# A change to a kernel

A Trainium2 kernel in raw Bass. Each change is traced through the code before it is run; then its result is given, and at the end why.

## The inputs

From the reference program:

~~~python
D_MODEL = 1024
BATCH = 1
SEQ = 256
DEPTH = 2
HEAD_DIM = 64
BLOCK = 128
A_HEADS = 8
A_KV_HEADS = 2
WINDOW = 128
B_HEADS = 8
FOX_BIAS_INIT = 3.0
C_HEADS = 8
IDX_HEADS = 4
IDX_DIM = 64
DSA_TOPK_MAX = 256
D_HEADS = 8
MLA_Q_RANK = 256
MLA_KV_RANK = 128
MLA_NOPE = 64
MLA_ROPE = 32
MLA_V = 64
ROPE_THETA = 10000.0
N_EXPERTS = 16
N_GROUPS = 4
EXPERTS_PER_GROUP = N_EXPERTS // N_GROUPS
TOPK_GROUPS = 1
TOPK_EXPERTS = 2
D_FF_EXPERT = 512
LN_EPS = 1e-5
RMS_EPS = 1e-6
ALPHA = (2 * DEPTH) ** 0.25
BETA = (8 * DEPTH) ** -0.25
N_EVEN = (DEPTH + 1) // 2
N_ODD = DEPTH // 2
MIX_WIDTH = A_HEADS * HEAD_DIM + B_HEADS * HEAD_DIM
EVEN_SIZES = (A_HEADS * HEAD_DIM, A_KV_HEADS * HEAD_DIM, A_KV_HEADS * HEAD_DIM,
              B_HEADS * HEAD_DIM, B_HEADS * HEAD_DIM, B_HEADS * HEAD_DIM, B_HEADS)
EVEN_VALUE_SLOTS = (2, 5)
ODD_VALUE_SLOTS = (2,)
N_SUB = 3
HALF_STEP = 0.5
D_FF = 2816
CONV_WIDTH = 4
EPS = 1e-6
LRU_WIDTH = D_MODEL
LRU_HEADS = 8
LRU_C = 8.0
def setup_inputs(seed=0):
    out = dict(first_inputs(seed))
    for name, value in second_inputs(seed + 1).items():
        if name != "x":
            out[name + "_2"] = value
    return out
def setup_inputs(seed=0):
    import zlib
    import numpy as np
    out = dict(_drawn_inputs(seed))
    spreads = {}
    factors = {'even_b_f': 40.008,
     'even_sinks': 2.713,
     'odd_q_norm': 8.0,
     'odd_kv_norm': 8.0,
     'lru_ba_2': 8.0,
     'lru_bx_2': 8.0,
     'ssd_conv_b_2': 3.327,
     'ssd_d_2': 3.231,
     'mlstm_conv_b_2': 2.97,
     'mlstm_norm_g_2': 2.886,
     'mlstm_skip_2': 4.309}
    for name, (base, spread) in spreads.items():
        noise = np.random.default_rng([zlib.crc32(name.encode()), seed]).standard_normal(out[name].shape)
        drawn = base * np.exp(spread * noise) if base else spread * noise
        out[name] = jnp.asarray(drawn.astype(out[name].dtype))
    for name, factor in factors.items():
        out[name] = (out[name] * factor).astype(out[name].dtype)
    return out
~~~

## The kernel

This version passes the check below. Parts that the changes do not touch are left out, as marked.

~~~python
from contextlib import ExitStack
import numpy as np
import concourse.bass as bass
from concourse import mybir
ALU = mybir.AluOpType
ACT = mybir.ActivationFunctionType
F32 = mybir.dt.float32
F32R = mybir.dt.float32r
AX = mybir.AxisListType
P = 128
T = 256
TT = T // P
D = 1024
KD = D // P
HD = 64
MW = P + T
NEG = -1.0e30
SLOTS = 2
SLOT = 6 * D
FG = 256
CH = FG // P
# ... lines 22 to 26 left out
FFN_G = DFF // FG
ALPHA = 4.0 ** 0.25
LN_EPS, EPS = 1e-5, 1e-6
# ... lines 30 to 35 left out
C_ID, C_NEGW, C_NEGC, C_CAUS, C_TRIT, C_BD, C_COS, C_SIN, C_TIE, NCONST = np.cumsum(
# ... lines 37 to 39 left out
        self.name, self.kind, self.n, self.u, self.cb, self.ub, self.v2, self.me = name, kind, n, u, cb, ub, v2, me
# ... lines 41 to 43 left out
        self.pieces, self.used, self.n_proj, self.before, self.direct = [], [], 0, None, None
class Head:
    def __init__(self, kind, h, dk, scale, at, q, k, v):
        self.kind, self.h, self.dk, self.scale, self.at, self.q, self.k, self.v = kind, h, dk, scale, at, q, k, v
# ... lines 48 to 73 left out
    at, out = 0, {}
# ... lines 75 to 86 left out
        src = w.rearrange("(k p) n -> p k n", p=P)
# ... lines 88 to 94 left out
        r.n_proj = len(r.pieces)
    def output(r, w):
        src = w.rearrange("(k p) n -> p k n", p=P)
# ... lines 98 to 103 left out
        r.wb, r.pb, r.sb = used, pieces, splits
# ... lines 105 to 145 left out
        if r.kind in ("even", "moe", "odd"):
# ... lines 147 to 149 left out
    for r, after in zip(work, work[1:]):
        after.before = r
    for r, after in zip(plan, plan[1:]):
        r.scaled_by_pool = r.kind in ("even", "moe", "odd") and after.kind in ("even", "moe", "odd")
    return items, plan, v2
def program(nc, a, out):
    items, plan, v2_end = make_plan(a)
    with ExitStack() as ctx:
        sems = {}
        def S(name):
            if name not in sems:
                sems[name] = ctx.enter_context(nc.semaphore(name))
            return sems[name]
        def sb(name, shape, dt=F32):
# ... lines 164 to 166 left out
        XN = sb("XN", [P, TT, D])
        XT = sb("XT", [P, KD, T])
        ROWB = sb("ROWB", [P, 2, D])
        CON = sb("CON", [P, NCONST])
        COL = sb("COL", [P, ROW_TILES * P])
        MOD = sb("MOD", [P, 2, 72])
        MODA = sb("MODA", [P, 6, KD])
        MODG = sb("MODG", [P, 6, KD])
        ONES = sb("ONES", [P, T])
# ... lines 176 to 180 left out
        BF = sb("BF", [16, 8])
        WQKV = sb("WQKV", [P, 3, 16, 4])
        WGT = sb("WGT", [P, 6, 2, 8, 4])
        ST = sb("ST", [P, 192])
        NAR = 16128
        WGH, WGL = (sb(n, [P, 2, 2 * KD * P], F32R) for n in ("WGH", "WGL"))
# ... lines 187 to 192 left out
        PS = ctx.enter_context(nc.psum_tensor("PS", [P, 8, 512], F32))
        PSY = PS[:, 0:4, :].rearrange("p (t h) n -> p t (h n)", t=TT)
        ID = CON[:, C_ID:C_ID + P]
        def carve(at, *shape):
            n = int(np.prod(shape))
            assert at + n <= NAR, (at, n)
            v = AR[:, at:at + n]
            if len(shape) > 1:
                names = "abcd"[:len(shape)]
                v = v.rearrange(f"p ({' '.join(names)}) -> p {' '.join(names)}",
                                **{k: s for k, s in zip(names, shape)})
            return v
        def col(name, i=0, n=1):
            c = ROWS[name][0] + i
            return COL[:, c:c + n]
# ... lines 208 to 210 left out
            def c(self, ins):
                self.n += 1
                ins.then_inc(S(self.name), 1)
                self.e.wait_ge(S(self.name), self.n)
# ... lines 215 to 229 left out
        DQ = carve(A1, TT, 8, 96)
        DKV = carve(A1 + 1536, TT, 8, 128)
        DK = carve(A1 + 3584, TT, 8, 96)
        SELM = carve(A1 + 5120, MW)
        SCR = carve(A1 + 5120 + MW, MW)
        TMPS = carve(A1 + 5120 + 2 * MW, MW)
# ... lines 236 to 251 left out
        XL = carve(2048, 8, T)
        ZH = carve(4096, 8, T)
        XBC = carve(6144, 12, T)
        RAW = carve(9216, 2, T + 3)
        HWA = carve(9216 + 520, 8, P)
        HWX = carve(9216 + 520 + 1024, 8, P)
        H1 = carve(11784, 8, T)
        H2 = carve(11784 + 2048, 8, T)
        RG = XN[:, :, :].rearrange("p t (k d) -> p (t k) d", d=T)
        IG = XT
        AC = ROWB[:, 1, 0:T]
        DTR = ROWB[:, 1, T:2 * T]
        SPH = carve(11784 + 2048, 6, T)
# ... lines 265 to 279 stand in the diff
        block = ctx.enter_context(nc.Block())
        def units_of(name):
            out_ = []
            if name == "even":
# ... lines 284 to 288 left out
                for h in range(8):
                    out_.append(Head(kind="fox", h=h, dk=HD, scale=HD ** -0.5, at=512 + HD * h,
                                                q=TM[:, :, 768 + HD * h:768 + HD * h + HD],
                                                k=TM[:, :, 1280 + HD * h:1280 + HD * h + HD],
# ... lines 293 to 304 stand in the diff
        AFTER = {r.name: after for r, after in zip(work, work[1:])}
        HYB_TILES = [k for lo, hi in HYB_SPANS for k in range(lo // P, -(-hi // P))]
        TILE_OF = {r.name: [(p, j) for p in range(r.n_proj) for j in range(-(-r.pieces[p][3] // P))]
                   for r in plan if r.name in ("hyb", "mlstm")}
# ... lines 309 to 314 stand in the diff
            for j in range(per):
# ... lines 316 to 469 left out
                        pool.wait_ge(S("tile_out"), EV_BASE["hyb"] + HYB_TILES.index(2 * q + 1) + 1)
# ... lines 471 to 483 left out
        def _(pe):
# ... lines 485 to 507 left out
            def out_rows(r, half=0):
                for q in range(4):
                    out_piece(r, r.n_proj + 4 * half + q, 2 * q, r.sb + KD // 2 * (1 + half))
            def out_piece(r, p, k0, split):
                pe.wait_ge(S("piece_lo"), r.pb + p + 1)
                pe.wait_ge(S("x_low"), split + k0 // 2 + 1)
                _, hi, lo = piece(r, p)
                for k in range(2):
                    for t in range(TT):
                        for q, (x_, w_) in enumerate(((XTH, hi), (XTH, lo), (XTL, hi))):
                            for h in range(2):
                                ins = mm(PSY[:, t, 512 * h:512 * h + 512], x_[:, k0 + k, t * P:(t + 1) * P],
                                         w_[:, k, 512 * h:512 * h + 512], start=p == r.n_proj and k == 0 and q == 0,
                                         stop=p == len(r.pieces) - 1 and k == 1 and q == 2, skip_group_check=True)
                ins.then_inc(S("w_used"), 1)
# ... lines 523 to 546 left out
                    pe.wait_ge(S("tile_out"), EV_BASE[r.name] + f - banks + 1)
# ... lines 548 to 585 left out
                def values(i):
                    u, w, b = r.ub + i, units[i], i % 2
                    pe.wait_ge(S("pt"), u + 1)
                    if u >= 2:
                        pe.wait_ge(S("o"), u - 1)
                    mm(PS[:, 6 + b, 0:HD], PT[:, b, 0:P], w.v[:, 0, :], start=True, stop=True)
                    mm(PS[:, 6 + b, HD:2 * HD], PT[:, b, P:2 * P], w.v[:, 0, :], start=True, stop=False)
                    mm(PS[:, 6 + b, HD:2 * HD], PT[:, b, 2 * P:3 * P], w.v[:, 1, :], start=False, stop=True)\
                        .then_inc(S("o_ps"), 1)
# ... lines 595 to 746 left out
            def hyb(r):
                trn(r.u, XN)
                for f in range(37):
# ... lines 750 to 752 left out
                    if f == LRU_AT:
# ... lines 754 to 766 stand in the diff
                for m, src in enumerate((AC, DTR)):
                    for t in range(TT):
# ... lines 769 to 775 stand in the diff
                            ins = nc.tensor.transpose(PS[:, 4 + 2 * t + j, c * P:(c + 1) * P],
# ... lines 777 to 796 left out
                def head(h):
                    pe.wait_ge(S("mt"), h + 1)
                    if h % 2 == 0 and h >= 4:
                        pe.wait_ge(S("ys"), h // 2 - 1)
                    o = 64 * (h % 2)
                    b = 6 + (h // 2) % 2
                    mm(PS[o:o + 64, b, 0:T], RG_XD[:, 0, 64 * h:64 * h + 64], EH[:, h % 2, 0:T],
# ... lines 804 to 822 stand in the diff
                for f in range(32):
                    project_tile(r, f, 6)
# ... lines 825 to 833 stand in the diff
                            b = 2 + q % 4
# ... lines 835 to 852 stand in the diff
# ... lines 853 to 858 left out
                    if h >= 2:
                        pe.wait_ge(S("ym_read"), h - 1)
                    for t in range(TT):
                        for j in range(4):
                            ins = mm(PS[:, 2 + t, j * P:(j + 1) * P], XM[:, 4 * h + j, 3 + t * P:3 + (t + 1) * P],
                                     BD[:, 2, j, :], start=True, stop=True)
# ... lines 865 to 870 stand in the diff
                    mm(PS[:, 4, P:T], one, MR[0:4, 1, P:T], start=True, stop=True)
                    mm(PS[:, 4, T:MW], tri, ID, start=True, stop=False)
                    mm(PS[:, 4, T:MW], one, MR[0:4, 1, P:T], start=False, stop=True).then_inc(S("mspread"), 1)
# ... lines 874 to 879 left out
                def values(h):
                    pe.wait_ge(S("pm"), h + 1)
                    pe.wait_ge(S("v2"), 2 * (h + 1))
                    for t in range(TT):
                        for s in range(t + 1):
                            c0 = s * T if t == s else P
                            ins = mm(PS[:, 4, MW + t:MW + t + 1], PM[:, c0:c0 + P], ONES[:, 0:1],
                                     start=s == 0, stop=s == t)
                    for t in range(TT):
                        for s in range(t + 1):
                            c0 = s * T if t == s else P
                            ins = mm(PS[:, 6 + t, :], PM[:, c0:c0 + P], VM[:, s, :], start=s == 0, stop=s == t)
                    ins.then_inc(S("num_ps"), 1)
# ... lines 893 to 918 stand in the diff
# ... lines 919 to 922 left out
        VAR, SD, RSTD, SSQ = ST[:, 28:30], ST[:, 30:32], ST[:, 32:34], ST[:, 34:36]
# ... lines 924 to 933 left out
        SPL = ST[:, 96:104]
        NSPL = ST[:, 104:112]
        SPA = [ST[:, 112 + 8 * i:120 + 8 * i] for i in range(5)]
        ENM = ST[:, 152:160].rearrange("p (t h) -> p t h", t=TT)
# ... lines 938 to 943 stand in the diff
# ... lines 944 to 946 left out
            def root(out_, in_):
                count["sqrt"] += 1
                act.wait_ge(S("var"), count["sqrt"])
                f(out_, in_, ACT.Sqrt).then_inc(S("sd"), 1)
            def softplus_exp(e, a_):
                count["sp"] += 1
                act.wait_ge(S("sp_a"), count["sp"])
                f(e, a_, ACT.Exp, scale=-1.0).then_inc(S("sp_e"), 1)
            def trn_out(r, u, mod=False, norm=False):
                for k in range(KD):
                    act.wait_ge(S("xt_ps"), 4 * u + k // 2 + 1)
                    src = PS[:, 4 + k // 2, (k % 2) * T:(k % 2 + 1) * T]
# ... lines 959 to 968 left out
            def squares(r):
                for t in range(TT):
                    act.wait_ge(S("xres"), TT * r.v2 + t + 1)
                    f(XN[:, t, :], X[:, t, :], ACT.Square, accum_out=SSQ[:, t:t + 1]).then_inc(S("ssq"), 1)
                root(SD, VAR)
                act.wait_ge(S("rstd"), r.v2 + 1)
                f(XN[:, 1, :], X[:, 1, :], ACT.Copy, scale=RSTD[:, 1:2]).then_inc(S("xn1"), 1)
            def high(r, p):
                if p >= len(r.pieces):
                    return
                n = r.pieces[p][0]
                act.wait_ge(S(f"w_land{n % SLOTS}"), 48 * (n // SLOTS + 1))
                if p >= 2:
                    act.wait_ge(S("w_used"), r.used[p - 2])
                elif r.cb:
                    act.wait_ge(S("gate_up"), r.cb)
                raw, hi, _ = piece(r, p)
                f(hi, raw, ACT.Copy).then_inc(S("piece_hi"), 1)
# ... lines 987 to 1131 left out
                f(raw, PS[:, f_ % banks, 0:T], ACT.Copy).then_inc(S("tile_out"), 1)
            def tile_out(r, f_, dst, banks):
                act.wait_ge(S("w_used"), r.wb + f_ + 1)
                f(dst, PS[:, f_ % banks, 0:T], ACT.Copy).then_inc(S("tile_out"), 1)
            def hyb(r):
# ... lines 1137 to 1141 left out
                for f_, k in enumerate(HYB_TILES):
# ... lines 1143 to 1155 left out
                    elif k == 36:
                        act.wait_ge(S("w_used"), r.wb + f_ + 1)
                        act.wait_ge(S("small_load"), 16 * N_SMALL)
                        f(SPH[0:16, 4, :], PS[0:16, f_ % 6, 0:T], ACT.Identity, bias=BF[0:16, 1:2]).then_inc(S("tile_out"), 1)
# ... lines 1160 to 1164 left out
                    if f_ == 8:
                        softplus_exp(SPA[1], SPA[0])
# ... lines 1167 to 1182 stand in the diff
                        .then_inc(S("gelu_tanh"), 1)
                for h in range(16):
                    act.wait_ge(S("spread"), h + 1)
                    if h >= 2:
                        act.wait_ge(S("head_ps"), h - 1)
# ... lines 1188 to 1213 stand in the diff
                gate_row_out(r)
                for f_ in range(32):
                    if f_ < 16:
                        tap(r, f_, XM[:, f_, 3:], 6, XC[:, f_, :], "mlstm_conv_w_2", "mlstm_conv_b_2", 16, f_)
                    else:
# ... lines 1219 to 1239 stand in the diff
                    else:
                        act.wait_ge(S("kq_ps"), h)
                        act.wait_ge(S("num_ps"), h)
# ... lines 1243 to 1258 stand in the diff
                prepare(AFTER[r.name])
            def final():
                for t in range(TT):
                    act.wait_ge(S("xres"), TT * v2_end + t + 1)
                    f(XN[:, t, :], X[:, t, :], ACT.Square, accum_out=SSQ[:, t:t + 1]).then_inc(S("ssq"), 1)
# ... lines 1264 to 1270 left out
        def _(dve):
# ... lines 1272 to 1275 left out
            def mark():
                marks[0] += 1
                return V.memset(MARKS[0:1, marks[0]:marks[0] + 1], 0.0)
            def ts(out_, in_, s1, s2=None, o1=ALU.mult, o2=None):
                return V.tensor_scalar(out_, in_, s1, s2, o1, o2) if o2 is not None else \
                    V.tensor_scalar(out_, in_, s1, s2, o1)
            def tt(out_, x_, y_, op=ALU.mult):
                return V.tensor_tensor(out_, x_, y_, op)
            def stt(out_, x_, s, y_, o1, o2):
                return V.scalar_tensor_tensor(out=out_, in0=x_, scalar=s, in1=y_, op0=o1, op1=o2)
            def root(rstd, sd):
                count["var"] += 1
                mark().then_inc(S("var"), 1)
                dve.wait_ge(S("sd"), count["var"])
                c(V.reciprocal(rstd, sd))
# ... lines 1291 to 1306 left out
            def low(r, p):
                if p >= len(r.pieces):
                    return
                dve.wait_ge(S("piece_hi"), r.pb + p + 1)
                raw, hi, lo = piece(r, p)
                tt(lo, raw, hi.bitcast(F32), ALU.subtract).then_inc(S("piece_lo"), 1)
# ... lines 1313 to 1317 left out
            def split_tiles(n, k0, src):
                V.tensor_copy(XTH[:, k0:k0 + 2, :], src).then_inc(S("x_high"), 1)
                dve.wait_ge(S("x_high"), n + 1)
                tt(XTL[:, k0:k0 + 2, :], src, XTH[:, k0:k0 + 2, :].bitcast(F32), ALU.subtract).then_inc(S("x_low"), 1)
# ... lines 1322 to 1347 left out
            def squares(r=None):
                if r:
                    first_low(r, 0)
                count["ssq"] += 2
                dve.wait_ge(S("ssq"), count["ssq"])
                c(ts(VAR, SSQ, 1.0 / D, EPS, ALU.mult, ALU.add))
                root(RSTD, SD)
# ... lines 1355 to 1359 left out
            def diagonals(r):
                i = r.layer * 3 + r.sub
                c(tt(DG, bc(ID.unsqueeze(1), (P, KD, P)), bc(MODG[:, i, :].unsqueeze(2), (P, KD, P))))
                mark().then_inc(S("diag"), 1)
            def residual_gate(r):
                dve.wait_ge(S("row"), r.v2 + 1)
                dve.wait_ge(S("w_used"), r.we)
                for t in range(TT):
# ... lines 1368 to 1374 stand in the diff
                        u, w, b = r.ub + i - 2, units[i - 2], i % 2
# ... lines 1376 to 1380 left out
                        tt(XN[:, :, w.at:w.at + HD], PS[:, 6 + b, 0:2 * HD].rearrange("p (t d) -> p t d", t=TT),
                           bc(RC[:, b, :].unsqueeze(2), (P, TT, HD))).then_inc(S("o"), 1)
                    if i < n:
# ... lines 1384 to 1408 left out
                                c(ins)
# ... lines 1410 to 1415 stand in the diff
                        if u >= 2:
# ... lines 1417 to 1457 left out
            def odd(r):
# ... lines 1459 to 1472 left out
                mark().then_inc(S("cqn"), 1)
                c(ts(WI, TMO[:, :, 960:964], 1.0 / 16))
                for h in range(4):
                    dve.wait_ge(S("dots"), h + 1)
                    for t, (c0, c1) in enumerate(BLK):
                        dst = SCR if h == 0 else TMPS
                        c(ts(dst[:, c0:c1], PS[:, 4 + h, c0:c1], 0.0, WI[:, t, h:h + 1], ALU.max, ALU.mult))
# ... lines 1480 to 1494 stand in the diff
                    rope(DQ[:, t, :, 64:80], DQ[:, t, :, 80:96], DQ[:, t, :, 64:80], DQ[:, t, :, 80:96],
# ... lines 1496 to 1500 left out
                dve.wait_ge(S("dkv"), 1)
# ... lines 1502 to 1508 stand in the diff
                for p in range(r.n_proj, len(r.pieces)):
# ... lines 1510 to 1640 left out
            def hyb(r):
# ... lines 1642 to 1646 left out
                for f_, k in enumerate(HYB_TILES):
# ... lines 1648 to 1651 left out
                        dve.wait_ge(S("tile_out"), EV_BASE["hyb"] + f_ + 1)
                        conv4(XL[:, k - 8, :], RAW[:, k % 2, :], "lru_conv_w_2", "lru_conv_b_2", 8, k - 8, "conv")
                    if 24 <= k < 36:
                        dve.wait_ge(S("tile_out"), EV_BASE["hyb"] + f_ + 1)
                        conv4(XBC[:, k - 24, :], RAW[:, k % 2, :], "ssd_conv_w_2", "ssd_conv_b_2", 12, k - 24, "conv")
                    if f_ == 8:
# ... lines 1658 to 1661 left out
                        mark().then_inc(S("spl"), 1)
                    if f_ == DT_AT + 1:
                        dve.wait_ge(S("row_ps"), r.v2 + 1)
                        dve.wait_ge(S("a_exp"), 1)
                        c(ts(BF[0:16, 5:6], BF[0:16, 5:6], -1.0))
                        dve.wait_ge(S("tile_out"), EV_BASE["hyb"] + DT_AT + 1)
                        softplus(DTR[0:16, :], SPH[0:16, 4, :], *[SPH[0:16, k_, :] for k_ in range(4)])
# ... lines 1669 to 1679 stand in the diff
                        c(tt(IG[:, :, :], IG[:, :, :], XL))
                    if f_ == LRU_AT + 15:
                        dve.wait_ge(S("sd"), count["var"])
# ... lines 1683 to 1696 stand in the diff
                dve.wait_ge(S("acd"), 1)
# ... lines 1698 to 1708 left out
                def ys(k):
# ... lines 1710 to 1739 stand in the diff
                c(V.memset(XM[:, :, 0:3], 0.0))
                split_x(r)
                diagonals(r)
                for k in range(16):
                    if k % 2 == 0:
                        low(r, k // 2 + 2)
                    dve.wait_ge(S("tile_out"), EV_BASE["mlstm"] + k + 1)
                    conv4(XC[:, k, :], XM[:, k, :], "mlstm_conv_w_2", "mlstm_conv_b_2", 16, k, "mconv")
                dve.wait_ge(S("mconv"), 16)
# ... lines 1749 to 1792 stand in the diff
                        diag(5 + h)
                    dve.wait_ge(S("num_ps"), h + 1)
                    dve.wait_ge(S("enm"), 1)
                    den = PS[:, 4, MW:MW + 2]
                    c(ts(DEN, den, -1.0))
                    tt(DEN, DEN, den, ALU.max).then_inc(S("den_read"), 1)
                    dve.wait_ge(S("den_read"), h + 1)
# ... lines 1800 to 1809 left out
                    mark().then_inc(S("hn"), 1)
# ... lines 1811 to 1813 left out
                    dve.wait_ge(S("zm"), 1)
# ... lines 1815 to 1821 stand in the diff
# ... lines 1822 to 1824 left out
                for q in range(4):
                    low(r, r.n_proj + q + 2)
                    dve.wait_ge(S("w_used"), r.used[r.n_proj + q])
# ... lines 1828 to 1863 left out
~~~

## The check

Each version is built for the chip and then run in the instruction-level simulator with its race detector on. The run must end, and the outputs must be finite and agree with the reference within bounds. A version can fail by a data race, a semaphore race, a deadlock, NaN or inf, wrong values, a read of memory that it has not written, or a refusal by the build. The simulator fills memory that was never written with NaN and refuses most reads of bytes that still belong to an earlier tile. The race detector takes semaphore waits and drains, with what follows from them, as order. Queue order serves between TensorE's matmuls and transposes, except in the row-tile case below; on another engine it does not order a compute instruction's write after an earlier compute instruction's read, whatever the distance. It also counts as data races, when nothing orders them, two engines on one PSUM bank and 32-partition quadrant, reads included; two matmuls from different row tiles of one tiling mode into one bank and quadrant; and two Pool instructions in which different Q7 cores both read or both write the same 16 partitions, the cores being counted from each operand's start partition. A wait on an engine's compute instruction covers its earlier compute instructions. Most reads of SBUF or PSUM bytes last written under another tensor's name are refused, padding included.

## Change 1, to the kernel above

~~~diff
--- before.py
+++ after.py
@@ -265,15 +265,16 @@
         EH = carve(11784, 2, MW)
         CBM = carve(11784 + 2 * MW, 2, MW)
         ACD = carve(11784 + 4096, 64)
-        H2_RS = carve(11784, 2, T)
+        H2_RS = carve(11784 + 2048, 2, T)
         XM = carve(0, 16, T + 3)
         ZM = carve(4144, 16, T)
         XC = carve(8240, 16, T)
         BD = carve(12336, 3, 4, P)
+        BDS = [BD, XN[:, :, :].rearrange("p t d -> p (t d)")[:, 0:12 * P].rearrange("p (w j n) -> p w j n", w=3, j=4)]
         EM = carve(13872, MW)
         PM = carve(13872 + MW, MW)
         MR = carve(13872 + 2 * MW, 4, T)
-        SPX = XN[:, :, :].rearrange("p t (k d) -> p (t k) d", d=T)
+        SPX = [XN[0:4, 1, i * T:(i + 1) * T] for i in range(4)] + [EM[0:4, 0:T], PM[0:4, 0:T]]
         NQ = XT
         VM = XN[:, 0, :].rearrange("p (t d) -> p t d", t=TT)
         HN = XN[:, 1, :].rearrange("p (t d) -> p t d", t=TT)
@@ -293,12 +294,12 @@
                                                 v=TM[:, :, 1792 + HD * h:1792 + HD * h + HD]))
             else:
                 for h in range(8):
+                    out_.append(Head(kind="mla", h=h, dk=96, scale=96 ** -0.5, at=512 + HD * h,
+                                                q=DQ[:, :, h, :], k=DK[:, :, h, :], v=DKV[:, :, h, HD:2 * HD]))
+                for h in range(8):
                     out_.append(Head(kind="dsa", h=h, dk=HD, scale=HD ** -0.5, at=HD * h,
                                                 q=TMO[:, :, HD * h:HD * h + HD], k=TMO[:, :, 512:576],
                                                 v=TMO[:, :, 576:640]))
-                for h in range(8):
-                    out_.append(Head(kind="mla", h=h, dk=96, scale=96 ** -0.5, at=512 + HD * h,
-                                                q=DQ[:, :, h, :], k=DK[:, :, h, :], v=DKV[:, :, h, HD:2 * HD]))
             return out_
         BLK = [(0, P), (P, MW)]
         work = [r for r in plan if r.kind != "mod"]
@@ -309,6 +310,7 @@
         DT_AT = HYB_TILES.index(36)
         EV_BASE = {"hyb": 0, "mlstm": 37 if any(r.name == "hyb" for r in plan) else 0}
         LRU_AT = 12
+        NORMED_BANK = (2, 2, 2, 4)
         RG_XD = XN
         def run_turns(eng, total, per, body):
             n = (total - 2) // per
@@ -754,13 +756,14 @@
                         pe.wait_ge(S("lru_load"), 32)
                         pe.wait_ge(S("conv"), 8)
                         pe.wait_ge(S("row"), r.v2 + 1)
-                        for i in range(8):
-                            b = 6 + i % 2
-                            if i >= 2:
-                                pe.wait_ge(S("lru_gates"), 2 * (i - 1))
-                            mm(PS[:, b, 0:T], HWA[:, i, :], XL[:, i, :], start=True, stop=True)
-                            mm(PS[:, b, T:2 * T], HWX[:, i, :], XL[:, i, :], start=True, stop=True)\
-                                .then_inc(S("lru_ps"), 1)
+                    if LRU_AT <= f < LRU_AT + 8:
+                        i = f - LRU_AT
+                        b = 6 + i % 2
+                        if i >= 2:
+                            pe.wait_ge(S("lru_gates"), 2 * (i - 1))
+                        mm(PS[:, b, 0:T], HWA[:, i, :], XL[:, i, :], start=True, stop=True)
+                        mm(PS[:, b, T:2 * T], HWX[:, i, :], XL[:, i, :], start=True, stop=True)\
+                            .then_inc(S("lru_ps"), 1)
                 pe.wait_ge(S("lru_gates"), 16)
                 pe.wait_ge(S("tile_out"), EV_BASE["hyb"] + 37)
                 pe.wait_ge(S("ssd_rows"), 1)
@@ -769,7 +772,7 @@
                         ins = nc.tensor.transpose(PS[:, 1, 32 * m + 16 * t:32 * m + 16 * t + 16],
                                                   src[0:16, t * P:(t + 1) * P], ID[0:16, 0:16])
                 ins.then_inc(S("acd_ps"), 1)
-                pe.wait_ge(S("xbc"), 1)
+                pe.wait_ge(S("xbc"), 3)
                 for t in range(TT):
                     for j in range(2):
                         for c in range(4):
@@ -804,19 +807,27 @@
                        start=True, stop=False)
                     mm(PS[o:o + 64, b, P:T], RG_XD[:, 1, 64 * h:64 * h + 64], EH[:, h % 2, T:MW],
                        start=False, stop=True).then_inc(S("head_ps"), 1)
+                def squares(g):
+                    pe.wait_ge(S("sq"), g + 1)
+                    for j in range(4):
+                        ins = mm(PS[:, 4, 0:T], ONES[:, 0:P], XBC[:, 4 * g + j, :], start=j == 0, stop=j == 3)
+                    ins.then_inc(S("sq_ps"), 1)
+                def lru_out(q):
+                    out_piece(r, r.n_proj + q, 2 * q, r.sb + KD // 2)
                 for h in range(18):
+                    if h == 12:
+                        pe.wait_ge(S("eh"), 2 * 11)
+                        squares(0)
+                        lru_out(2)
+                        pe.wait_ge(S("sq_out"), 1)
                     if h < 16:
                         spread(h)
                     if h >= 2:
                         head(h - 2)
-                    if h >= 4 and h % 3 == 1 and h < 16:
-                        q = h // 3 - 1
-                        out_piece(r, r.n_proj + q, 2 * q, r.sb + KD // 2)
-                pe.wait_ge(S("sq"), 1)
-                for g in range(2):
-                    for j in range(4):
-                        ins = mm(PS[:, 4 + g, 0:T], ONES[:, 0:P], XBC[:, 4 * g + j, :], start=j == 0, stop=j == 3)
-                    ins.then_inc(S("sq_ps"), 1)
+                    if h in (5, 8):
+                        lru_out((h - 5) // 3)
+                lru_out(3)
+                squares(1)
                 out_rows(r, 1)
             def mlstm(r):
                 trn(r.u, XN)
@@ -825,9 +836,10 @@
                     if f == 1:
                         gate_row(r)
                 pe.wait_ge(S("tile_out"), EV_BASE["mlstm"] + 32)
-                pe.wait_ge(S("xc"), 1)
+                pe.wait_ge(S("row"), r.v2 + 1)
                 for h in range(4):
                     pe.wait_ge(S("bd"), h + 1)
+                    pe.wait_ge(S("xc"), h + 1)
                     for w in range(3):
                         for j in range(4):
                             q = (h * 3 + w) * 4 + j
@@ -835,18 +847,19 @@
                             if q >= 4:
                                 pe.wait_ge(S("qkv1"), q - 3)
                             src = XM[:, 4 * h + j, 3:] if w == 2 else XC[:, 4 * h + j, :]
-                            mm(PS[:, b, 0:T], BD[:, w, j, :], src, start=True, stop=True).then_inc(S("qkv1_ps"), 1)
+                            mm(PS[:, b, 0:T], BDS[h % 2][:, w, j, :], src, start=True, stop=True).then_inc(S("qkv1_ps"), 1)
                             if q >= 2:
                                 gates_add(q - 2)
                 gates_add(46)
                 gates_add(47)
-                pe.wait_ge(S("gtok_in"), 1)
-                for m in range(2):
-                    for t in range(TT):
-                        ins = nc.tensor.transpose(PS[:, 2, 8 * m + 4 * t:8 * m + 4 * t + 4],
-                                                  MR[0:4, 2 + m, t * P:(t + 1) * P], ID[0:4, 0:4])
-                ins.then_inc(S("gtok_ps"), 1)
-                pe.wait_ge(S("gtok"), 1)
+                def gates_by_token():
+                    pe.wait_ge(S("gtok_in"), 1)
+                    for m in range(2):
+                        for t in range(TT):
+                            ins = nc.tensor.transpose(PS[:, 7, 8 * m + 4 * t:8 * m + 4 * t + 4],
+                                                      MR[0:4, 2 + m, t * P:(t + 1) * P], ID[0:4, 0:4])
+                    ins.then_inc(S("gtok_ps"), 1)
+                    pe.wait_ge(S("gtok"), 1)
                 def scores(h):
                     pe.wait_ge(S("bd"), 4 + h + 1)
                     for w in range(2):
@@ -865,6 +878,8 @@
                         ins.then_inc(S("v2_ps"), 1)
                     if h:
                         pe.wait_ge(S("den_read"), h)
+                    if h == 0:
+                        gates_by_token()
                     one, tri = bc(ID[0:4, h:h + 1], (4, P)), CON[:, C_CAUS:C_CAUS + P]
                     mm(PS[:, 4, 0:P], tri, ID, start=True, stop=False)
                     mm(PS[:, 4, 0:P], one, MR[0:4, 1, 0:P], start=False, stop=True)
@@ -893,26 +908,31 @@
                 def normed(h):
                     pe.wait_ge(S("hn"), h + 1)
                     pe.wait_ge(S("v2"), 2 * min(h + 2, 4))
+                    b = NORMED_BANK[h]
                     for j in range(4):
                         for t in range(TT):
-                            ins = nc.tensor.transpose(PS[:, 2 + j // 2, (j % 2) * T + t * P:(j % 2) * T + (t + 1) * P],
+                            ins = nc.tensor.transpose(PS[:, b + j // 2, (j % 2) * T + t * P:(j % 2) * T + (t + 1) * P],
                                                       HN[:, t, j * P:(j + 1) * P], ID)
                     ins.then_inc(S("hn_ps"), 1)
                 scores(0)
-                for h in range(4):
+                for h in range(3):
                     values(h)
-                    if h < 3:
-                        scores(h + 1)
+                    scores(h + 1)
                     normed(h)
-                pe.wait_ge(S("ym_read"), 4)
-                out_rows(r)
+                values(3)
+                pe.wait_ge(S("ym_read"), 3)
+                for q in range(4):
+                    out_piece(r, r.n_proj + q, 2 * q, r.sb + KD // 2)
+                    if q == 1:
+                        pe.wait_ge(S("den_read"), 4)
+                        normed(3)
                 out_rows(r, 1)
             def gates_add(q):
                 h, w, j = q // 12, q // 4 % 3, q % 4
                 pe.wait_ge(S("qkv1"), q + 1)
                 k = w * 16 + 4 * h + j
                 at = 64 * (k // 8) + 4 * (k % 8)
-                mm(PS[0:36, 0, 0:T], WGT[:, :, :, :, :].rearrange("p g m k e -> p (g m k e)")[:, at:at + 36], NQ[:, q % 8, :],
+                mm(PS[0:36, 6, 0:T], WGT[:, :, :, :, :].rearrange("p g m k e -> p (g m k e)")[:, at:at + 36], NQ[:, q % 8, :],
                    start=q == 0, stop=q == 47).then_inc(S("gadd"), 1)
             if plan[0].kind != "even":
                 columns()
@@ -938,6 +958,7 @@
         GTOK = ST[:, 160:176].rearrange("p (m t h) -> p m t h", m=2, t=TT)
         DEN = ST[:, 176:178]
         M8 = ST[:, 178:186]
+        M8B = ST[:, 104:112]
         @block.scalar
         def _(act):
             L = Lane(act, "act")
@@ -1167,16 +1188,16 @@
                     if f_ == DT_AT + 1:
                         f(BF[0:16, 5:6], BF[0:16, 2:3], ACT.Exp).then_inc(S("a_exp"), 1)
                         softplus_exp(SPH[0:16, 1, :], SPH[0:16, 0, :])
-                    if f_ == LRU_AT:
-                        lru_gates()
-                    if f_ == LRU_AT + 2:
-                        lru_decay()
-                    if f_ == LRU_AT + 11:
+                    if LRU_AT <= f_ < LRU_AT + 8:
+                        lru_gates(f_ - LRU_AT)
+                    if f_ == LRU_AT + 12:
                         root(RG, RG)
-                    if k == 31:
+                    if k == 1:
+                        f(ZH, ZH, ACT.Silu).then_inc(S("zsilu"), 1)
                         act.wait_ge(S("conv"), 20)
-                        f(XBC, XBC, ACT.Silu).then_inc(S("xbc"), 1)
-                        f(ZH, ZH, ACT.Silu).then_inc(S("zsilu"), 1)
+                    if k in (3, 5, 7):
+                        xbc = XBC[:, 4 * (k // 2 - 1):4 * (k // 2), :]
+                        f(xbc, xbc, ACT.Silu).then_inc(S("xbc"), 1)
                 for q in range(4):
                     act.wait_ge(S("gelu_step"), 3 * q + 3)
                     f(H2[:, 2 * q:2 * q + 2, :], H2[:, 2 * q:2 * q + 2, :], ACT.Tanh, scale=0.7978845608028654)\
@@ -1188,26 +1209,26 @@
                     for t, (c0, c1) in enumerate(((0, T), (T, MW))):
                         f(EH[:, h % 2, c0:c1], PS[:, 4 + h % 2, c0:c1], ACT.Exp,
                           bias=ACD[:, 16 * t + h:16 * t + h + 1]).then_inc(S("eh"), 1)
-                    if h >= 4 and h % 3 == 1 and h < 16:
-                        high(r, r.n_proj + h // 3 + 1)
-                root(H2_RS, H2_RS)
+                    if h in (7, 10):
+                        high(r, r.n_proj + h // 3)
+                    if h == 14:
+                        high(r, r.n_proj + 4)
+                root(H2_RS[:, 0, :], H2_RS[:, 0, :])
+                high(r, r.n_proj + 5)
+                root(H2_RS[:, 1, :], H2_RS[:, 1, :])
                 for p in range(r.n_proj + 4, len(r.pieces)):
                     high(r, p + 2)
                 prepare(AFTER[r.name])
-            def lru_gates():
-                for i in range(8):
-                    act.wait_ge(S("lru_ps"), i + 1)
-                    b = 6 + i % 2
-                    f(RG[:, i, :], PS[:, b, 0:T], ACT.Sigmoid, bias=col("lru_ba_2", i)).then_inc(S("lru_gates"), 1)
-                    f(IG[:, i, :], PS[:, b, T:2 * T], ACT.Sigmoid, bias=col("lru_bx_2", i)).then_inc(S("lru_gates"), 1)
-            def lru_decay():
-                act.wait_ge(S("spl"), 1)
-                act.wait_ge(S("lru_gates"), 16)
-                for i in range(8):
-                    f(H1[:, i, :], RG[:, i, :], ACT.Exp, scale=NSPL[:, i:i + 1])
-                for i in range(8):
-                    c(f(RG[:, i, :], RG[:, i, :], ACT.Tanh, scale=SPL[:, i:i + 1]))
-                f(ST[0:1, 94:95], ST[0:1, 96:97], ACT.Copy).then_inc(S("lru_at"), 1)
+            def lru_gates(i):
+                act.wait_ge(S("lru_ps"), i + 1)
+                b = 6 + i % 2
+                f(RG[:, i, :], PS[:, b, 0:T], ACT.Sigmoid, bias=col("lru_ba_2", i)).then_inc(S("lru_gates"), 1)
+                f(IG[:, i, :], PS[:, b, T:2 * T], ACT.Sigmoid, bias=col("lru_bx_2", i)).then_inc(S("lru_gates"), 1)
+                if i == 0:
+                    act.wait_ge(S("spl"), 1)
+                act.wait_ge(S("lru_gates"), 2 * i + 1)
+                f(H1[:, i, :], RG[:, i, :], ACT.Exp, scale=NSPL[:, i:i + 1])
+                f(RG[:, i, :], RG[:, i, :], ACT.Tanh, scale=SPL[:, i:i + 1]).then_inc(S("lru_at"), 1)
             def mlstm(r):
                 squares(r)
                 trn_out(r, r.u, True)
@@ -1219,21 +1240,18 @@
                         tile_out(r, f_, ZM[:, f_ - 16, :], 6)
                     if f_ % 2 == 1:
                         high(r, (f_ + 1) // 2 + 1)
-                    if f_ == 27:
-                        act.wait_ge(S("mconv"), 16)
-                        f(XC, XC, ACT.Silu).then_inc(S("xc"), 1)
-                act.wait_ge(S("tile_out"), EV_BASE["mlstm"] + 32)
-                f(ZM, ZM, ACT.Silu).then_inc(S("zm"), 1)
+                    if f_ in (21, 24, 27, 30):
+                        h = (f_ - 21) // 3
+                        act.wait_ge(S("mconv"), 4 * h + 4)
+                        f(XC[:, 4 * h:4 * h + 4, :], XC[:, 4 * h:4 * h + 4, :], ACT.Silu).then_inc(S("xc"), 1)
                 for q in range(48):
                     act.wait_ge(S("qkv1_ps"), q + 1)
                     if q >= 8:
                         act.wait_ge(S("gadd"), q - 7)
                     f(NQ[:, q % 8, :], PS[:, 2 + q % 4, 0:T], ACT.Copy).then_inc(S("qkv1"), 1)
                 act.wait_ge(S("gadd"), 48)
-                f(SPX[0:4, 4, :], PS[32:36, 0, 0:T], ACT.Copy).then_inc(S("f_row"), 1)
-                softplus_exp(SPX[0:4, 1, :], SPX[0:4, 0, :])
-                act.wait_ge(S("gtok"), 1)
-                f(ENM, GTOK[:, 1, :, :], ACT.Exp, scale=-1.0).then_inc(S("enm"), 1)
+                f(SPX[4], PS[32:36, 6, 0:T], ACT.Copy).then_inc(S("f_row"), 1)
+                softplus_exp(SPX[1], SPX[0])
                 for h in range(4):
                     if h == 0:
                         act.wait_ge(S("gadd"), 48)
@@ -1243,16 +1261,21 @@
                     for q in range(8):
                         act.wait_ge(S("qk2_ps"), 8 * h + q + 1)
                         f(NQ[:, q, :], PS[:, q % 2, 0:T], ACT.Copy).then_inc(S("qk2"), 1)
+                    if h:
+                        root(SD, VAR)
                     for t in range(TT):
                         act.wait_ge(S("v2_ps"), 2 * h + t + 1)
                         if h == 0:
-                            act.wait_ge(S("v_free"), 1)
+                            act.wait_ge(S("gadd"), 48)
                         f(VM[:, t, :], PS[:, 2 + t, :], ACT.Copy).then_inc(S("v2"), 1)
+                    if h == 0:
+                        act.wait_ge(S("gtok"), 1)
+                        f(ENM, GTOK[:, 1, :, :], ACT.Exp, scale=-1.0).then_inc(S("enm"), 1)
                     act.wait_ge(S("mspread"), h + 1)
                     for t, (c0, c1) in enumerate(((0, T), (T, MW))):
                         f(EM[:, c0:c1], PS[:, 4, c0:c1], ACT.Exp, bias=GTOK[:, 0, t, h:h + 1]).then_inc(S("em_exp"), 1)
-                    if h:
-                        root(SD, VAR)
+                    if h == 0:
+                        f(ZM, ZM, ACT.Silu).then_inc(S("zm"), 1)
                 root(SD, VAR)
                 for p in range(r.n_proj, len(r.pieces)):
                     high(r, p + 2)
@@ -1368,7 +1391,7 @@
                     c(tt(XN[:, t, :], PSY[:, t, :], ROWB[:, 0, :]))
                     tt(X[:, t, :], X[:, t, :], XN[:, t, :], ALU.add).then_inc(S("xres"), 1)
                 dve.wait_ge(S("xres"), TT * (r.v2 + 2))
-            def attention(r, units):
+            def attention(r, units, beside=None):
                 n = len(units)
                 for i in range(n + 2):
                     if i >= 2:
@@ -1410,6 +1433,8 @@
                         if w.kind == "window":
                             ins = ts(NM[:, b, :], NM[:, b, :], NSINK[:, w.h:w.h + 1], None, ALU.min)
                         ins.then_inc(S("nm"), 1)
+                    if beside:
+                        beside(i)
                     if 1 <= i <= n:
                         u, b = r.ub + i - 1, (i - 1) % 2
                         dve.wait_ge(S("pt_ps"), u + 1)
@@ -1480,15 +1505,9 @@
                     if h:
                         c(tt(SCR, SCR, TMPS, ALU.add))
                 c(tt(SCR, SCR, CON[:, C_CAUS:C_CAUS + MW], ALU.add))
-                for c0, c1 in BLK:
-                    for _k in range(8):
-                        c(V.max(M8, SCR[:, c0:c1]))
-                        c(V.match_replace(SCR[:, c0:c1], M8, SCR[:, c0:c1], -3.0e38))
-                c(ts(SELM, SCR, -2.0e38, None, ALU.is_le))
-                c(ts(SELM, SELM, 1.0, -NEG, ALU.subtract, ALU.mult))
                 mark().then_inc(S("dsa"), 1)
                 dve.wait_ge(S("dq"), 1)
-                s4 = [SCR[:, 128 * i:128 * i + 128] for i in range(3)] + [TMPS[:, 0:128]]
+                s4 = [SELM[:, 128 * i:128 * i + 128] for i in range(3)] + [TMPS[:, 0:128]]
                 for t in range(TT):
                     cos = CON[:, C_COS + 16 * t:C_COS + 16 * t + 16]
                     sin = CON[:, C_SIN + 16 * t:C_SIN + 16 * t + 16]
@@ -1502,7 +1521,16 @@
                 c(V.tensor_copy(DK[:, 0, :, 0:64], DKV[:, 0, :, 0:64]))
                 c(V.tensor_copy(DK[:, 1, :, 0:64], DKV[:, 1, :, 0:64]))
                 mark().then_inc(S("mla_ready"), 1)
-                attention(r, units_of("odd"))
+                def select(i):
+                    if i < 8:
+                        for b, (c0, c1) in enumerate(BLK):
+                            m8 = M8[:, 0:8] if b == 0 else M8B
+                            c(V.max(m8, SCR[:, c0:c1]))
+                            c(V.match_replace(SCR[:, c0:c1], m8, SCR[:, c0:c1], -3.0e38))
+                    if i == 7:
+                        c(ts(SELM, SCR, -2.0e38, None, ALU.is_le))
+                        c(ts(SELM, SELM, 1.0, -NEG, ALU.subtract, ALU.mult))
+                attention(r, units_of("odd"), select)
                 for t in range(TT):
                     mark().then_inc(S(f"xn{t}"), 1)
                 split_x(r, True)
@@ -1669,11 +1697,10 @@
                         c(ts(SPH[0:16, 4, :], DTR[0:16, :], BF[0:16, 5:6]))
                         c(V.tensor_tensor_scan(AC[0:16, :], ONES[0:16, :], SPH[0:16, 4, :], 0.0, ALU.mult, ALU.add))
                         mark().then_inc(S("ssd_rows"), 1)
-                    if f_ == LRU_AT + 7:
-                        dve.wait_ge(S("lru_at"), 1)
-                        c(ts(H2, RG, 1.0, None, ALU.add))
-                        c(V.reciprocal(H2, H2))
-                        c(stt(RG, RG, 2.0, H2, ALU.mult, ALU.mult))
+                    if f_ == LRU_AT + 8:
+                        dve.wait_ge(S("lru_at"), 8)
+                        c(tt(H2, H1, H1))
+                        c(stt(RG, H2, 1.0, RG, ALU.add, ALU.mult))
                         count["var"] += 1
                         mark().then_inc(S("var"), 1)
                         mark().then_inc(S("h2_free"), 1)
@@ -1683,14 +1710,13 @@
                         c(tt(IG[:, :, :], IG[:, :, :], RG))
                         for i in range(8):
                             c(V.tensor_tensor_scan(XL[:, i, :], H1[:, i, :], IG[:, i, :], 0.0, ALU.mult, ALU.add))
-                for k in range(0, KD, 2):
-                    dve.wait_ge(S("gelu_tanh"), k // 2 + 1)
+                def gelu(q):
+                    k = 2 * q
+                    dve.wait_ge(S("gelu_tanh"), q + 1)
                     g, h_ = GA[:, k:k + 2, :], H2[:, k:k + 2, :]
                     c(stt(h_, h_, 1.0, g, ALU.add, ALU.mult))
                     c(stt(g, h_, 0.5, XL[:, k:k + 2, :], ALU.mult, ALU.mult))
-                    if k == 0:
-                        dve.wait_ge(S("w_used"), r.used[r.n_proj - 1])
-                    split_tiles(r.sb + KD // 2 + k // 2, k, g)
+                    split_tiles(r.sb + KD // 2 + q, k, g)
                 dve.wait_ge(S("acd_ps"), 1)
                 c(ts(ACD[:, 0:32], PS[:, 1, 0:32], -1.0))
                 V.tensor_copy(ACD[:, 32:64], PS[:, 1, 32:64]).then_inc(S("acd"), 1)
@@ -1710,30 +1736,47 @@
                     dve.wait_ge(S("head_ps"), 2 * k + 2)
                     stt(XBC[:, k, :], XBC[:, k, :], SSDD[:, k:k + 1], PS[:, 6 + k % 2, 0:T], ALU.mult, ALU.add)\
                         .then_inc(S("ys"), 1)
+                def gated(g):
+                    dve.wait_ge(S("ys"), 4 * (g + 1))
+                    dve.wait_ge(S("zsilu"), 1)
+                    z, y = ZH[:, 4 * g:4 * g + 4, :], XBC[:, 4 * g:4 * g + 4, :]
+                    c(tt(z, z, y))
+                    tt(y, z, z).then_inc(S("sq"), 1)
+                def mean_square(g):
+                    dve.wait_ge(S("sq_ps"), g + 1)
+                    ts(H2_RS[:, g, :], PS[:, 4, 0:T], 1.0 / 512, EPS, ALU.mult, ALU.add).then_inc(S("sq_out"), 1)
+                    dve.wait_ge(S("sq_out"), g + 1)
                 for h in range(17):
                     if h < 16:
                         dve.wait_ge(S("eh"), 2 * (h + 1))
                         tt(EH[:, h % 2, :], EH[:, h % 2, :], CBM[:, h // 8, :]).then_inc(S("mt"), 1)
-                    if h >= 4 and h % 3 == 1 and h < 16:
-                        low(r, r.n_proj + h // 3 + 1)
+                    if h in (2, 4, 6, 8):
+                        gelu(h // 2 - 1)
+                    if h in (7, 10):
+                        low(r, r.n_proj + h // 3)
                     if h >= 3 and h % 2 == 1:
                         ys((h - 3) // 2)
+                    if h == 9:
+                        gated(0)
+                    if h == 11:
+                        mean_square(0)
+                    if h == 14:
+                        low(r, r.n_proj + 4)
                 ys(7)
-                dve.wait_ge(S("ys"), 8)
-                dve.wait_ge(S("zsilu"), 1)
-                c(tt(ZH, ZH, XBC[:, 0:8, :]))
-                c(tt(XBC[:, 0:8, :], ZH, ZH))
-                mark().then_inc(S("sq"), 1)
-                for g in range(2):
-                    dve.wait_ge(S("sq_ps"), g + 1)
-                    c(ts(H2_RS[:, g, :], PS[:, 4 + g, 0:T], 1.0 / 512, EPS, ALU.mult, ALU.add))
-                root(H2_RS, H2_RS)
-                for k in range(8):
-                    c(stt(ZH[:, k, :], ZH[:, k, :], col("ssd_norm_g_2", k), H2_RS[:, k // 4, :], ALU.mult, ALU.mult))
-                    if k % 2 == 1:
-                        split_tiles(r.sb + KD + k // 2, k - 1, ZH[:, k - 1:k + 1, :])
-                for p in range(r.n_proj + 4, len(r.pieces)):
-                    low(r, p + 2)
+                gated(1)
+                def normed(g):
+                    root(H2_RS[:, g, :], H2_RS[:, g, :])
+                    for k in range(4 * g, 4 * g + 4):
+                        c(stt(ZH[:, k, :], ZH[:, k, :], col("ssd_norm_g_2", k), H2_RS[:, g, :], ALU.mult, ALU.mult))
+                        if k % 2 == 1:
+                            dve.wait_ge(S("w_used"), r.used[r.n_proj + k // 2])
+                            split_tiles(r.sb + KD + k // 2, k - 1, ZH[:, k - 1:k + 1, :])
+                normed(0)
+                mean_square(1)
+                low(r, r.n_proj + 5)
+                normed(1)
+                low(r, r.n_proj + 6)
+                low(r, r.n_proj + 7)
                 residual_gate(r)
             def mlstm(r):
                 begin(r)
@@ -1749,44 +1792,45 @@
                 def diag(n):
                     h = n % 4
                     dve.wait_ge(S("small_load"), 16 * N_SMALL)
-                    if n >= 1:
-                        dve.wait_ge(S("qkv1_ps"), 12 * min(n, 4))
+                    bd = BDS[n % 2] if n < 4 else BD
+                    if 2 <= n <= 4:
+                        dve.wait_ge(S("qkv1_ps"), 12 * (n - 1))
                     if n >= 5:
                         dve.wait_ge(S("v2_ps"), 2 * (n - 4))
                     for w in range(3):
                         for j in range(4):
-                            ins = tt(BD[:, w, j, :].rearrange("p (n o) -> p n o", o=4),
+                            ins = tt(bd[:, w, j, :].rearrange("p (n o) -> p n o", o=4),
                                      bc(WQKV[:, w, 4 * h + j, :].unsqueeze(1), (P, 32, 4)),
                                      CON[:, C_BD:C_BD + 128].rearrange("p (n o) -> p n o", o=4))
                             if (w, j) != (2, 3):
                                 c(ins)
                     ins.then_inc(S("bd"), 1)
+                diag(0)
+                diag(1)
                 for p in range(10, r.n_proj + 2):
                     low(r, p)
-                for h in range(4):
-                    diag(h)
+                for n in range(2, 5):
+                    diag(n)
                 dve.wait_ge(S("gadd"), 48)
                 F_, NMR, G_, MR_ = (MR[0:4, k, :] for k in range(4))
-                x_ = SPX[0:4, 4, :]
+                x_ = SPX[4]
                 dve.wait_ge(S("f_row"), 1)
                 c(ts(x_, x_, -1.0, BF[0:4, 4:5], ALU.mult, ALU.subtract))
-                softplus(SPX[0:4, 5, :], x_, *[SPX[0:4, k, :] for k in range(4)])
-                c(ts(SPX[0:4, 5, :], SPX[0:4, 5, :], -1.0))
-                c(V.tensor_tensor_scan(F_, ONES[0:4, :], SPX[0:4, 5, :], 0.0, ALU.mult, ALU.add))
-                c(stt(G_, PS[0:4, 0, 0:T], BF[0:4, 3:4], F_, ALU.add, ALU.subtract))
+                softplus(SPX[5], x_, *SPX[0:4])
+                c(ts(SPX[5], SPX[5], -1.0))
+                c(V.tensor_tensor_scan(F_, ONES[0:4, :], SPX[5], 0.0, ALU.mult, ALU.add))
+                c(stt(G_, PS[0:4, 6, 0:T], BF[0:4, 3:4], F_, ALU.add, ALU.subtract))
                 c(V.tensor_tensor_scan(x_, ONES[0:4, :], G_, 0.0, ALU.mult, ALU.max))
                 c(tt(MR_, F_, x_, ALU.add))
                 c(ts(NMR, x_, -1.0))
                 mark().then_inc(S("gtok_in"), 1)
-                mark().then_inc(S("v_free"), 1)
                 dve.wait_ge(S("gtok_ps"), 1)
-                V.tensor_copy(GTOK.rearrange("p m t h -> p (m t h)"), PS[:, 2, 0:16]).then_inc(S("gtok"), 1)
+                V.tensor_copy(GTOK.rearrange("p m t h -> p (m t h)"), PS[:, 7, 0:16]).then_inc(S("gtok"), 1)
                 dve.wait_ge(S("gtok"), 1)
                 def probs(h):
                     dve.wait_ge(S("em_exp"), 2 * (h + 1))
                     dve.wait_ge(S("kq_ps"), h + 1)
                     stt(PM, PS[:, 5, 0:MW], 512 ** -0.5, EM, ALU.mult, ALU.mult).then_inc(S("pm"), 1)
-                diag(4)
                 probs(0)
                 for h in range(4):
                     if h < 3:
@@ -1815,7 +1859,8 @@
                     for j in range(4):
                         k = 4 * h + j
                         c(ts(XC[:, k, :], XC[:, k, :], col("mlstm_skip_2", k)))
-                        c(stt(XC[:, k, :], PS[:, 2 + j // 2, (j % 2) * T:(j % 2 + 1) * T], col("mlstm_norm_g_2", k),
+                        c(stt(XC[:, k, :], PS[:, NORMED_BANK[h] + j // 2, (j % 2) * T:(j % 2 + 1) * T],
+                              col("mlstm_norm_g_2", k),
                               XC[:, k, :], ALU.mult, ALU.add))
                         c(tt(ZM[:, k, :], ZM[:, k, :], XC[:, k, :]))
                     mark().then_inc(S("ym_read"), 1)
~~~

### Trace

1. The diff in order.
 - Views: H2_RS moves to 13832; new BDS over XN; SPX becomes four XN rows plus EM and PM.
 - Odd units: mla heads go before dsa heads.
 - Constants: NORMED_BANK = (2,2,2,4); M8B = ST 104:112.
 - PE hyb: LRU matmuls one per tile at f 12..19; `xbc` wait 3; `squares(g)` in bank 4; `lru_out` at h 5, 8, 12 and after the loop.
 - PE mlstm: `xc` per head; wait on `row`; gates in bank 6; gate transposes in bank 7; `normed(3)` in banks 4-5 between output pieces.
 - ACT: gates and decay per tile; Silu at k 1, 3, 5, 7; split roots; `high` moved; XC Silu in quarters; ENM and ZM later; root before v2; `v_free` gone.
 - DVE: `select` beside attention; new decay formula; `gelu`, `gated`, `mean_square`, `normed`; `diag` on two buffers.

2. LRU on PE and ACT. At f=12, i=0 uses bank 6; i=1 uses bank 7; i=2 waits `lru_gates` 2, given by gates(0). At f=19, i=7 waits 12. ACT handles i at the same tile index. The `row` wait precedes i=0, and project tiles use banks 0-5. No cycle: closed.

3. ACT decay: `act.wait_ge(S("lru_gates"), 2 * i + 1)` covers sigmoid RG[i]. Exp then reads RG[i] and Tanh writes RG[i] in place. Does anything order that write after the Exp's read? No wait is printed between them, and by the check's rule queue order does not serve. The removed code had Exp of tile 0, seven more Exps, then Tanh of tile 0, also without a printed wait. The body of `f` is left out, so the page cannot say what it adds. The rule names no distance, so adjacency alone is no new kind of hazard. This stays the main residual risk of a race.

4. Decay arithmetic. H1 is a = exp(-s r), RG is tanh(s r) = (1-a²)/(1+a²). `c(tt(H2, H1, H1))` then (H2+1)*RG gives 1-a². The old 2t/(1+t) is the same number. `lru_at` 8 covers every H1, IG and RG write of ACT. `h2_free` follows the last H2 read, which is inside `c`.

5. Silu timing. ZH Silu at k=1 now comes before the `conv` 20 wait. HYB_SPANS is left out. The old wait for `conv` 20 at k=31 requires tiles 32-35 before 31; the new one needs tiles 0-7 after 31. The printed lines do not contradict that. If so, ZH tiles lie many tiles back: the `w_used` wait of tile f follows PE's wait on `tile_out` f-5, which orders the ZH writes. XBC gives three increments for 4 tiles each, and PE waits for 3.

6. Hyb arena. EH is 11784-12552, CBM to 13320, H2_RS 13832-14344, which is H2 tiles 0 and 1. `gelu(0)`, their last reader, runs at h=2 in `c`; `mean_square(0)` writes at h=11. ACT's Tanh there is before `gelu_tanh` 1. `gelu` dropped its `w_used` wait; at h=2 DVE has passed `eh` 6, which follows PE's spread(2) and so all projections that read XTH. Closed.

7. Hyb pieces. `lru_out(0)` at PE h=5 needs x_low from gelu(0) (DVE h=2). ACT h=7 does `high(n_proj+2)`, waiting for that piece; DVE h=7 does low. PE h=8 uses gelu(1) (h=4). ACT h=10 does +3. PE h=12 does piece 2, with gelu(2) at h=6 and low at h=7. ACT h=14 does +4, waiting for piece 2. Order of `piece_lo` is 2,3,4,5,6,7. No cycle.

8. Bank 4 at h=12. PE waits `eh` 22, so ACT has read spread(10) from bank 4; spread(11) is in bank 5. `squares(0)` needs `sq` 1, from DVE h=9 after ys(3), which needs head_ps 8, given at PE h=9. DVE h=11 needs `eh` 24 and head_ps 10, both from PE h=11, then sq_ps 1. PE then waits `sq_out` 1 before spread(12). For squares(1), head(14) has waited mt 15, so bank 4 is read. Closed.

9. Hyb tail. DVE normed(0) waits for pieces 0 and 1 before XTH tiles 0-3 are overwritten. mean_square(1) needs squares(1), after lru_out(3), whose low was at h=10. Then low +5, normed(1) waiting for pieces 2 and 3. ACT does root, high +5, root, high +6: the same order. Counts of `var` and `sd` match.

10. Odd layer. SELM is 384 wide and holds three 128-column scratches exactly. select runs i=0..7, eight rounds per block as before; at i=7 it forms SELM, before the first dsa unit at i=8 on DVE. M8B aliases NSPL, which belongs to hyb and is computed there. The mask read, the waits on `dsa` and any index test in PE attention are left out; if DVE applies the mask, its order serves through the `c` waits. Nothing printed breaks.

11. mlstm buffers. BDS[1] is XN columns 0:1536. diag(1) writes it after `mconv` 16, hence after the transposes of XN. diag(2) waits 12 (head 0), diag(3) 24 (head 1), diag(4) 36 (head 2): each frees its own buffer. SPX rows in XN[:,1] overlap BDS[1] in 512 columns, but DVE's use follows `gadd` 48. VM is XN[:,0], apart from SPX, so `v_free` is not needed; ACT waits `gadd` 48. EM as SPX[4] is last read before `gtok_in`, and em_exp follows `mspread`, which follows `gtok`.

12. mlstm projections. ACT f=21 waits mconv 4; f=30 waits 16. DVE conv 14 needs low(9), from ACT f=15. DVE then does diag(0), diag(1) and low(10) on; PE tile 20 waits for low(10), and these diags wait only on small_load. No cycle. ZM Silu lost its `tile_out` wait, yet `gadd` 48 follows PE's wait on all 32 tiles.

13. Gate banks. Bank 6 is free after `row`. ACT reads rows 32-35 before `f_row`, DVE rows 0-3 afterwards; values(0), writing banks 6-7, waits `pm` 1, after both the G_ read and `gtok`. scores(0) gives v2_ps before waiting `gtok_in`, and ACT copies v2 before waiting `gtok`. No cycle.

14. ACT root before v2 for h≥1 needs head h-1's `var`. This works if probs(h) comes after that root on DVE; its place is left out, and the three hidden lines after `hn` have room for it.

15. normed(3). Banks 4 and 5 are free by `den_read` 4 and `pm` 4. Banks 2-3 are free by `ym_read` 3, banks 0-1 by `qk2`. Pieces 0 and 1 have highs at f 29 and 31 and lows in range(10, n_proj+2). They need x_low for tiles 0-3 before head 3 finishes. If the first splits stood after the head loop this would deadlock; the three hidden lines after `ym_read` fit splits inside it for heads 0 and 1.

16. Weighing. No printed line shows a certain fault. The riskiest new printed access is Tanh over RG[i] right after the Exp; second are the hidden places in steps 14 and 15. For the new bank use, `pe.wait_ge(S("sq_out"), 1)` and `den_read` 4 are among the waits that close the conflicts. The forecast is a pass, with race and deadlock as the remaining chances.

Verdict before the run: it passes the check (chance of passing: 72 in 100).

### Result

The version passed the check.

## Why change 1 passed

A near version failed with a data race:

~~~text
PsumBankConflict: PSUM bank conflict (core 0): Activation READ(PS) and the earlier PE WRITE(PS) both use PSUM bank 0, partitions 32-63, and nothing orders them: the earlier instruction is PE instruction #15505 and engine Activation is only synchronized with PE instructions through #15504.
Prior Instruction I-13645 :  PE Matmult wait:S[bd]>=5 out=[dt.float32@PS_set:[[4096, 128], [1, 256]]] in=[dt.float32@AR_set+8240:[[16128, 128], [1, 256]], dt.float32@AR_set+12336:[[16128, 128], [1, 128]]] start_tensor_calc=True stop_tensor_calc=True tile_size=(128, 128) tile_position=(0, 0)  update:S[qk2_ps]++1
[cut]
~~~

From that version to this one (the hunks that bear on the fault; 2 others are left out):

~~~diff
--- before.py
+++ after.py
@@ -837,4 +837,5 @@
                         gate_row(r)
                 pe.wait_ge(S("tile_out"), EV_BASE["mlstm"] + 32)
+                pe.wait_ge(S("row"), r.v2 + 1)
                 for h in range(4):
                     pe.wait_ge(S("bd"), h + 1)
@@ -932,5 +933,5 @@
                 k = w * 16 + 4 * h + j
                 at = 64 * (k // 8) + 4 * (k % 8)
-                mm(PS[0:36, 0, 0:T], WGT[:, :, :, :, :].rearrange("p g m k e -> p (g m k e)")[:, at:at + 36], NQ[:, q % 8, :],
+                mm(PS[0:36, 6, 0:T], WGT[:, :, :, :, :].rearrange("p g m k e -> p (g m k e)")[:, at:at + 36], NQ[:, q % 8, :],
                    start=q == 0, stop=q == 47).then_inc(S("gadd"), 1)
             if plan[0].kind != "even":
@@ -1250,5 +1251,5 @@
                     f(NQ[:, q % 8, :], PS[:, 2 + q % 4, 0:T], ACT.Copy).then_inc(S("qkv1"), 1)
                 act.wait_ge(S("gadd"), 48)
-                f(SPX[4], PS[32:36, 0, 0:T], ACT.Copy).then_inc(S("f_row"), 1)
+                f(SPX[4], PS[32:36, 6, 0:T], ACT.Copy).then_inc(S("f_row"), 1)
                 softplus_exp(SPX[1], SPX[0])
                 for h in range(4):
@@ -1819,5 +1820,5 @@
                 c(ts(SPX[5], SPX[5], -1.0))
                 c(V.tensor_tensor_scan(F_, ONES[0:4, :], SPX[5], 0.0, ALU.mult, ALU.add))
-                c(stt(G_, PS[0:4, 0, 0:T], BF[0:4, 3:4], F_, ALU.add, ALU.subtract))
+                c(stt(G_, PS[0:4, 6, 0:T], BF[0:4, 3:4], F_, ALU.add, ALU.subtract))
                 c(V.tensor_tensor_scan(x_, ONES[0:4, :], G_, 0.0, ALU.mult, ALU.max))
                 c(tt(MR_, F_, x_, ALU.add))
~~~

The easiest place to break was the PSUM bank holding the gate sums. The change builds `diag(4)` in `for n in range(2, 5)`, before `f_row` is waited for, so `bd` can reach 5 before the gate rows are read. `gates_by_token` also moved inside `scores(0)`, after its first matmuls. TensorE can therefore run from `gates_add(47)` straight into `scores(0)`, whose first outputs use banks 0 and 1.

The near version kept the sums in `PS[0:36, 0, 0:T]`. Its message names the `qk2_ps` matmul, with `wait:S[bd]>=5`, writing bank 0. The Activation read is likely `f(SPX[4], PS[32:36, 0, 0:T], ACT.Copy)`: it fits partitions 32-63, and its `gadd` wait fits cover ending one instruction short. Before the change, `gtok` before the scores and a late `diag(4)` kept them apart.

Bank 6 cures this. Its next writer is `values(0)`, behind `pe.wait_ge(S("pm"), h + 1)`, and DVE reaches `pm` only after `f_row` and the `G_` read. The added `row` wait likely keeps the sums off earlier readers of bank 6; removing it alone was not run. The message decides by bank and partition group; the Trainium skill likewise calls a TensorE write against a ScalarE read of one bank and quadrant a hardware error.

The trace in hindsight. The forecast was right. Step 13 decided it: `values(0)` waits `pm` 1, after the gate reads. It did not spell out that the early `diag(4)` lets `scores(0)` overtake those reads, which is why bank 0 no longer serves. 

Steps 5, 10, 14 and 15 rested partly on left-out lines, as did "Bank 6 is free after `row`" in step 13. The pass settles for the checker the in-place Tanh after the Exp in step 3, the root order in step 14 and the splits needed in step 15. It settles nothing about the chip.

To carry over. When operand building moves earlier or a handshake moves later, list which reads of a PSUM bank the old wait also protected, and find the next writer of that bank on TensorE. If that writer no longer waits for the reads, the bank needs a later writer or a wait.
